# A change to a kernel

A Trainium2 kernel in Tile for eight cores. Each change is traced through the code before it is run; then its result is given, and at the end why.

## The inputs

From the reference program:

~~~python
D_MODEL = 1024
BATCH = 1
SEQ = 512
DEPTH = 1
GRID_W = 64
CTX_LEN = 256
D_CONV = 1024
CONV_WIDTH = 31
N_HEADS = 8
QK_NOPE = 128
QK_ROPE = 64
V_DIM = 128
Q_LORA = 384
KV_LORA = 256
ROPE_THETA = 10000.0
Q_BLOCK = 128
ATTN_SCALE = (QK_NOPE + QK_ROPE) ** -0.5
D_FF = ((8 * D_MODEL // 3 + 255) // 256) * 256
EPS = 1e-6
_OFF_Q = 2 * D_CONV
_OFF_KV = _OFF_Q + Q_LORA
_OFF_KR = _OFF_KV + KV_LORA
_OFF_GATE = _OFF_KR + QK_ROPE
D_IN = _OFF_GATE + 2 * D_MODEL
kernel_name = "hybrid_conformer_mla_dit_block"
_first_inputs = setup_float32
_narrow_inputs = setup_float32
~~~

The reference program's inputs, by name, type and shape, before any split over the cores:

~~~text
x: bfloat16 [1, 512, 1024]
c: bfloat16 [1, 1024]
ctx: bfloat16 [1, 256, 1024]
c_ctx: bfloat16 [1024]
w_mod: bfloat16 [1, 1024, 6144]
b_mod: bfloat16 [1, 6144]
g_mix: bfloat16 [1, 1024]
g_ffn: bfloat16 [1, 1024]
w_in: bfloat16 [1, 1024, 4800]
g_q: bfloat16 [1, 384]
g_kv: bfloat16 [1, 256]
w_uq: bfloat16 [1, 384, 1536]
w_ukv: bfloat16 [1, 256, 2048]
w_o_mla: bfloat16 [1, 1024, 1024]
w_dw: bfloat16 [1, 31, 1024]
b_dw: bfloat16 [1, 1024]
ln_g: bfloat16 [1, 1024]
ln_b: bfloat16 [1, 1024]
w_pw: bfloat16 [1, 1024, 1024]
w_out: bfloat16 [1, 1024, 1024]
w_13: bfloat16 [1, 1024, 5632]
w_2: bfloat16 [1, 2816, 1024]
g_final: bfloat16 [1024]
~~~

## The kernel

This version passes the check below.

~~~python
import numpy as np
import concourse.bass as bass
import concourse.tile as tile
from concourse import mybir
BF = mybir.dt.bfloat16
H = mybir.dt.float16
F32 = mybir.dt.float32
AF = mybir.ActivationFunctionType
OP = mybir.AluOpType
AX = mybir.AxisListType
G = [list(range(8))]
P = 128
EPS = 1e-6
SCALE = 192.0 ** -0.5
ALL = ("core_a", "core_b", "hbm")
def input_shard_spec():
    return {
        "x": (None, ("core_a", "core_b"), None), "ctx": (None, ("core_a", "core_b"), None),
        "b_dw": (None, ALL),
        "w_dw": (None, None, ALL), "w_uq": (None, None, ALL), "w_ukv": (None, None, ALL),
    }
def _tables():
    tok = np.arange(512)
    inv = 10000.0 ** (-np.arange(0, 32, 2, dtype=np.float64) / 32.0)
    ang = np.zeros((64, 512))
    sgn = np.zeros((64, 1))
    for i in range(64):
        pos = tok // 64 if i < 32 else tok % 64
        ang[i] = pos * inv[i % 16]
        sgn[i] = -1.0 if (i % 32) < 16 else 1.0
    cs = np.concatenate([np.cos(ang), np.sin(ang) * sgn], axis=0)
    perm = np.zeros((128, 128))
    for i in range(64):
        perm[i, i] = 1.0
        perm[i ^ 16, 64 + i] = 1.0
    dup = np.zeros((128, 128))
    for i in range(64):
        for a in (0, 64):
            for b in (0, 64):
                dup[a + i, b + i] = 1.0
    big = np.concatenate([np.eye(128), perm, dup, cs], axis=1).astype(np.float16)
    flags = np.zeros((8, 128, 4), np.float32)
    for r in range(8):
        m = 1.0 - r % 2
        flags[r, :, 0] = m
        flags[r, :, 1] = 1.0 - m
        flags[r, :, 2] = 1.0 / 384 if r % 2 == 0 else 1.0 / 256
    return big, flags.reshape(1024, 4)
def kernel(tc: tile.TileContext, ins: dict, outs: list) -> None:
    nc = tc.nc
    v, act, pe, gp, sp = nc.vector, nc.scalar, nc.tensor, nc.gpsimd, nc.sync
    from contextlib import ExitStack
    es = ExitStack()
    es.enter_context(nc.allow_non_contiguous_dma("strided weight slices"))
    es.enter_context(nc.allow_low_precision("16-bit activations"))
    big_np, flag_np = _tables()
    cdram = nc.inline_tensor(big_np, name="ctab")
    fdram = nc.inline_tensor(flag_np, name="ftab")
    pool = es.enter_context(tc.sbuf_pool(name="sb", bufs=1))
    share = {"wm01": "B", "h2E0": "B", "wag": "C", "h2E2": "C", "hxE": "A", "yE": "A",
             "wl": "E", "x1E": "E", "yn": "f0", "x2": "f0", "ye": "f1", "h2": "f1",
             "latEx": "L", "wm24": "L", "w2": "w2", "hE0": "kp", "hE1": "krr", "hE2": "kn", "hh0": "vv", "hh1": "xn", "hh2": "cn", "m1": "sg",
             "ot": "w_out", "accP": "m2", "accPb": "uc2", "tmp0": "f0", "tmp1": "f1", "tmp2": "xn", "tmp3": "cn", "riE": "ct", "h2E1": "xt", "h2s": "w_o_mla", "yE": "w_pw", "x1b": "diag"}
    def T(shape, dt, name):
        return pool.tile(shape, dt, name=name, tag=share.get(name, name))
    def xchg(dst, src, stream, pat="R p f -> S p R f", a2a=False):
        with tc.collective(replica_groups=G, shared_outs=[dst], sems=1, stream=stream) as cc:
            (recv,) = cc.sems
            kw = {"rearrange" if a2a else "repeat": pat}
            inc = cc.remote_dma_broadcast_einops(dst, src, remote_sem=recv, **kw)
            cc.wait_inc(recv, inc, acquire=[dst])
    class Group:
        def __init__(self, outs, stream):
            self.cm = tc.collective(replica_groups=G, shared_outs=outs, sems=len(outs), stream=stream)
            self.cc = self.cm.__enter__()
            self.sems = list(self.cc.sems)
        def send(self, dst, src, pat="R p f -> S p R f", a2a=False):
            kw = {"rearrange" if a2a else "repeat": pat}
            sem = self.sems.pop(0)
            inc = self.cc.remote_dma_broadcast_einops(dst, src, remote_sem=sem, **kw)
            self.cc.wait_inc(sem, inc, acquire=[dst])
        def close(self):
            self.cm.__exit__(None, None, None)
    A2A = "R p S f -> S p R f"
    row = lambda ap: ap.flatten().rearrange("(a b) -> a b", b=P)
    ms = tc.manual_schedule(engines={mybir.EngineType.PE, mybir.EngineType.Activation, mybir.EngineType.DVE, mybir.EngineType.SP, mybir.EngineType.Pool})
    es.enter_context(ms)
    I32 = mybir.dt.int32
    epst = T([P, 1], F32, "epst")
    c2 = T([P, 2, 8], BF, "c2")
    xt = T([P, 1024], BF, "xt")
    ct = T([64, 1024], BF, "ct")
    ctab = T([P, 896], H, "ctab")
    vecA = T([61, P], BF, "vecA")
    vecC = T([64, P], BF, "vecC")
    fl = T([P, 4], F32, "fl")
    ident, perm, dup, csq = ctab[:, 0:P], ctab[0:64, P:2 * P], ctab[:, 2 * P:3 * P], ctab[:, 384:896]
    sp.dma_start(out=xt[:], in_=ins["x"][0])
    act.dma_start(out=c2[:, 0, :], in_=ins["c"][0].rearrange("(p k) -> p k", p=P))
    act.dma_start(out=c2[:, 1, :], in_=ins["c_ctx"][:].rearrange("(p k) -> p k", p=P))
    act.dma_start(out=ct[:], in_=ins["ctx"][0])
    act.preload_act_table_set("natural_log_exp_and_others")
    pid = sp.partition_id()
    c_id = pid % 2
    wmv = ins["w_mod"][0].rearrange("(p k) c -> p k c", p=P)
    winv = ins["w_in"][0].rearrange("(k p) c -> p k c", p=P)
    wm01 = T([P, 8, 256], BF, "wm01")
    sp.dma_start(out=wm01[:], in_=wmv[:, :, bass.ds(pid * 256, 256)])
    sp.dma_start(out=vecA[0:48, :], in_=row(ins["b_mod"][:, :]))
    sp.dma_start(out=vecA[48:56, :], in_=row(ins["g_mix"][:, :]))
    sp.dma_start(out=vecA[56:59, :], in_=row(ins["g_q"][:, :]))
    sp.dma_start(out=vecA[59:61, :], in_=row(ins["g_kv"][:, :]))
    sp.dma_start(out=fl[:], in_=fdram[bass.ds(pid * P, P), :])
    wl = T([P, 8, 384], BF, "wl")
    for k in (0, 2):
        sp.dma_start(out=wl[:, k:k + 2], in_=winv[:, k:k + 2, bass.ds(2048 + c_id * 384, 384)])
    v.memset(epst[:], EPS)
    ones = T([P, P], BF, "ones")
    v.memset(ones[:], 1.0)
    ss = T([P, 2], F32, "ss")
    rs = T([P, 2], F32, "rs")
    v.memset(ss[:], 1.0)
    gt = T([P, 3], F32, "gt")
    v.memset(gt[:], 1.0)
    up = T([P, 542], BF, "up")
    gp.memset(up[:], 0.0)
    kp = T([P, 768], H, "kp")
    gp.memset(kp[64:128, 512:768], 0.0)
    pidv = v.partition_id()
    tv = pidv // 2
    cv = pidv % 2
    def rsqrt(dst, src, scale):
        act.activation(dst, src, AF.Ln, scale=scale, bias=epst[:])
        act.activation(dst, dst, AF.Exp, scale=-0.5)
    wz = T([P, 512], BF, "wz")
    v.memset(wz[:], 0.0)
    def warm(n, tag):
        w = pp.tile([P, 512], F32, name="wrm", tag=tag, bufs=1)
        for _ in range(n):
            pe.matmul(w[:], wz[:, 0:P], wz[:], start=True, stop=True)
    psA = tc.psum_pool(name="psA", bufs=1)
    pp = psA.__enter__()
    small = lambda shape, dt, name: pp.tile(shape, dt, name=name, tag="small", bufs=1)
    xn = T([P, 1024], H, "xn")
    cn = T([64, 1024], H, "cn")
    ce = T([P, 16], F32, "ce")
    c2f = c2[:].rearrange("p j k -> p (j k)")
    v.tensor_scalar(ce[:], c2f, -80.0, None, OP.max)
    act.activation(ce[:], ce[:], AF.Exp, scale=-1.0)
    act.dma_start(out=ctab[:], in_=cdram[:, :])
    v.scalar_tensor_tensor(xn[:], xt[:], 1.0, xt[:], OP.mult, OP.mult, accum_out=ss[:, 0:1])
    act.activation(rs[:, 0:1], ss[:, 0:1], AF.Ln, scale=1.0 / 1024, bias=epst[:])
    act.activation(rs[:, 0:1], rs[:, 0:1], AF.Exp, scale=-0.5)
    v.tensor_scalar(ce[:], ce[:], 1.0, None, OP.add)
    v.reciprocal(ce[:], ce[:])
    sc = T([P, 8, 2], BF, "sc")
    v.tensor_tensor(sc[:].rearrange("p k j -> p j k"), ce[:].rearrange("p (j k) -> p j k", j=2), c2[:], OP.mult)
    act.activation(cn[:], ct[:], AF.Square, accum_out=ss[0:64, 1:2])
    act.activation(rs[:, 1:2], ss[:, 1:2], AF.Ln, scale=1.0 / 1024, bias=epst[:])
    act.activation(rs[:, 1:2], rs[:, 1:2], AF.Exp, scale=-0.5)
    v.tensor_scalar(xn[:], xt[:], rs[:, 0:1], None, OP.mult)
    v.tensor_copy(wl[0:1, 4, 0:1], xn[0:1, 0:1])
    sp.dma_start(out=wl[:, 4:8], in_=winv[:, 4:8, bass.ds(2048 + c_id * 384, 384)])
    wag = T([P, 2, 8, P], BF, "wag")
    for i in (1, 0):
        sp.dma_start(out=wag[:, i], in_=winv[:, :, bass.ds(i * 1024 + pid * P, P)])
    warm(4, "lp0")
    mp = small([P, 4], F32, "mp")
    for h in range(2):
        for k in range(8):
            pe.matmul(mp[:, 2 * h:2 * h + 2], wm01[:, k, h * P:(h + 1) * P], sc[:, k, :], start=(k == 0), stop=(k == 7))
    md = T([P, 4], F32, "md")
    v.tensor_copy(md[:], mp[:])
    mdE = T([P, 8, 4], F32, "mdE")
    xchg(mdE[:], md[:], "m")
    v.tensor_scalar(cn[:], ct[:], rs[0:64, 1:2], None, OP.mult)
    sp.dma_start(out=vecC[0:31, :], in_=ins["w_dw"][0])
    sp.dma_start(out=vecC[31:32, :], in_=ins["b_dw"][:, :])
    for i, n in enumerate(["g_ffn", "ln_g", "ln_b"]):
        act.dma_start(out=vecC[32 + 8 * i:40 + 8 * i, :], in_=row(ins[n][:, :]))
    act.dma_start(out=vecC[56:64, :], in_=row(ins["g_final"][:]))
    idb = T([P, P], BF, "idb")
    v.tensor_copy(idb[:], ident)
    xTp = [pp.tile([P, 4, P], H, name=f"xTp{i}") for i in range(2)]
    cTp = [pp.tile([P, 5 - 2 * i, 64], H, name=f"cTp{i}") for i in range(2)]
    for k in range(8):
        pe.transpose(xTp[k // 4][:, k % 4, :], xn[:, k * P:(k + 1) * P], ident)
    vpA = small([P, 61], BF, "vpA")
    pe.transpose(vpA[:], vecA[:], idb[0:61, 0:61])
    vA = T([P, 61], F32, "vA")
    v.tensor_copy(vA[:], vpA[:])
    warm(2, "lp1")
    for k in range(8):
        pe.transpose(cTp[k // 5][:, k % 5, :], cn[:, k * P:(k + 1) * P], ctab[0:64, 0:64])
    warm(2, "lp2")
    b1 = T([P, 8], F32, "b1")
    v.tensor_scalar(b1[:], vA[:, 8:16], 1.0, None, OP.add)
    mdv = mdE[:].rearrange("p r (h j) -> p (r h) j", h=2)
    bc2 = lambda ap: ap.unsqueeze(2).broadcast_to([P, 8, 2])
    tA = T([P, 8, 2], F32, "tA")
    tB = T([P, 8, 2], F32, "tB")
    v.tensor_tensor(tA[:], mdv[:, 8:16, :], bc2(b1[:]), OP.add)
    v.tensor_tensor(tB[:], mdv[:, 0:8, :], bc2(vA[:, 0:8]), OP.add)
    v.tensor_tensor(tA[:], tA[:], bc2(vA[:, 48:56]), OP.mult)
    wuq = T([P, 3, 192], BF, "wuq")
    wukv = T([P, 2, 256], BF, "wukv")
    hx = T([P, 8, 192], H, "hx")
    hxo = T([P, 512], H, "hxo")
    hxE = T([P, 8, 512], H, "hxE")
    wg = T([P, 8, 256], BF, "wg")
    mod_v = lambda out, src, k, j: v.tensor_scalar(out, src, tA[:, k, j:j + 1], tB[:, k, j:j + 1], OP.mult, OP.add)
    mod_a = lambda out, src, k, j: act.activation(out, src, AF.Identity, scale=tA[:, k, j:j + 1], bias=tB[:, k, j:j + 1])
    gr = Group([hxE[:, :, 0:256], hxE[:, :, 256:512]], "h")
    def own_half(i):
        v.tensor_copy(hxo[:, 256 * i:256 * i + 256].rearrange("p (k f) -> p k f", k=4), hx[:, 4 * i:4 * i + 4, bass.ds(cv * 64, 64)])
        gr.send(hxE[:, :, 256 * i:256 * i + 256], hxo[:, 256 * i:256 * i + 256])
    for k in range(4):
        mod_v(hx[:, k, 0:128], xTp[0][:, k, :], k, 0)
        mod_a(hx[:, 4 + k, 0:128], xTp[1][:, k, :], 4 + k, 0)
    own_half(0)
    for k in range(5):
        mod_v(hx[:, k, 128:192], cTp[0][:, k, :], k, 1)
        if k < 3:
            mod_a(hx[:, 5 + k, 128:192], cTp[1][:, k, :], 5 + k, 1)
        if k == 1:
            own_half(1)
    gr.close()
    for w in (wuq[0:1, 0, 0:1], wukv[0:1, 0, 0:1], wg[0:1, 0, 0:1]):
        v.tensor_copy(w, hxo[0:1, 511:512])
    sp.dma_start(out=wukv[:], in_=ins["w_ukv"][0].rearrange("(k p) c -> p k c", p=P))
    sp.dma_start(out=wuq[:], in_=ins["w_uq"][0].rearrange("(k p) c -> p k c", p=P))
    sp.dma_start(out=wg[:, 0:4], in_=winv[:, 0:4, bass.ds(2752 + pid * 256, 256)])
    gs = T([P, 3], F32, "gs")
    v.tensor_copy(gt[:, 0:2], vA[:, 59:61])
    v.tensor_scalar(gt[:], gt[:], fl[:, 1:2], None, OP.mult)
    v.scalar_tensor_tensor(gs[:], vA[:, 56:59], fl[:, 0:1], gt[:], OP.mult, OP.add)
    hxv = hxE[:].rearrange("p r (k f) -> p k r f", k=8)
    lps = [pp.tile([P, 192], F32, name=f"lp{j}", tag=f"lp{j}") for j in range(3)]
    for k in (0, 1, 5, 2, 6, 3, 4, 7):
        for j in range(3):
            pe.matmul(lps[j][:], wl[:, k, j * P:(j + 1) * P], hx[:, k, :], start=(k == 0), stop=(k == 7))
    xrp = pp.tile([P, 8, P], BF, name="xrp", tag="cTp1")
    for k in range(8):
        pe.transpose(xrp[:, k, :], xt[:, k * P:(k + 1) * P], idb[:])
    lsq = T([P, 3, 192], BF, "lsq")
    act.activation(lsq[:, 0, :], lps[0][:], AF.Square)
    act.activation(lsq[:, 1, :], lps[1][:], AF.Square)
    act.activation(lsq[:, 2, :], lps[2][:], AF.Square, scale=fl[:, 0:1])
    lsp = small([P, 192], F32, "lsp")
    for j in range(3):
        pe.matmul(lsp[:], ones[:], lsq[:, j, :], start=(j == 0), stop=(j == 2))
    lr = T([P, 192], F32, "lr")
    lrh = T([P, 192], H, "lrh")
    lr2 = T([P, 192], H, "lr2")
    act.activation(lr[:], lsp[:], AF.Ln, scale=fl[:, 2:3], bias=epst[:])
    act.activation(lrh[:], lr[:], AF.Exp, scale=-0.5)
    lg = T([P, 3, 192], H, "lg")
    for j in range(3):
        v.tensor_scalar(lg[:, j, :], lps[j][:], gs[:, j:j + 1], None, OP.mult)
    latx = T([P, 3, 128], H, "latx")
    latc = T([P, 3, 64], H, "latc")
    latEx = T([P, 8, 384], H, "latEx")
    latEc = T([P, 8, 192], H, "latEc")
    v.tensor_scalar(lr2[:], lrh[:], fl[:, 0:1], fl[:, 1:2], OP.mult, OP.add)
    gr = Group([latEx[:], latEc[:]], "l")
    for dst, e, c0, c1 in ((latx, latEx, 0, 128), (latc, latEc, 128, 192)):
        v.tensor_tensor(dst[:, 0:2, :], lg[:, 0:2, c0:c1], lrh[:, c0:c1].unsqueeze(1).broadcast_to([P, 2, c1 - c0]), OP.mult)
        v.tensor_tensor(dst[:, 2, :], lg[:, 2, c0:c1], lr2[:, c0:c1], OP.mult)
        gr.send(e[:], dst[:].rearrange("p j f -> p (j f)"))
    gr.close()
    us = T([P, 8, 128], BF, "us")
    attE = T([P, 8, 64], BF, "attE")
    gE = T([P, 8, 128], H, "gE")
    md2E = T([P, 32], F32, "md2E")
    gr = Group([us[:, :, 0:64], md2E[:].rearrange("p (r f) -> p r f", r=8), attE[:], gE[:]], "c")
    lvx = latEx[:].rearrange("p (t g) (j f) -> p g j t f", g=2, j=3)
    lvc = latEc[:].rearrange("p (t g) (j f) -> p g j t f", g=2, j=3)
    act.preload_act_table_set("exp_and_others")
    wsq = {n: T([P, 8, 1024], BF, n) for n in ("w_o_mla", "w_pw", "w_out")}
    wm24 = T([P, 8, 512], BF, "wm24")
    w13 = T([P, 8, 2, 384], BF, "w13")
    w2 = T([P, 22, 512], BF, "w2")
    f0 = nc.s_assert_within(pid * 384 - ((pid + 1) // 8) * 256, 0, 2432)
    pieces = {"wg": (wg[0:1, 4, 0:1], wg[:, 4:8], winv[:, 4:8, bass.ds(2752 + pid * 256, 256)]),
              "m24a": (wm24[0:1, 0, 0:1], wm24[:, 0:4], wmv[:, 0:4, bass.ds(2048 + pid * 512, 512)]),
              "m24b": (wm24[0:1, 4, 0:1], wm24[:, 4:8], wmv[:, 4:8, bass.ds(2048 + pid * 512, 512)])}
    for a_, n in (("o", "w_o_mla"), ("p", "w_pw"), ("t", "w_out")):
        wv = ins[n][0].rearrange("(k p) c -> p k c", p=P)
        for i in range(4):
            pieces[f"{a_}{i}"] = (wsq[n][0:1, 2 * i, 0:1], wsq[n][:, 2 * i:2 * i + 2, :], wv[:, 2 * i:2 * i + 2, :])
    w13v = ins["w_13"][0].rearrange("(k p) (h c) -> p k h c", p=P, h=2)
    for i, (k0, k1) in enumerate(((0, 4), (4, 6), (6, 8))):
        for h in range(2):
            pieces[f"f{2 * i + h}"] = (w13[0:1, k0, h, 0:1], w13[:, k0:k1, h, :], w13v[:, k0:k1, h, bass.ds(f0, 384)])
    w2v = ins["w_2"][0].rearrange("(t p) c -> p t c", p=P)
    for m in range(3):
        for i, ts in enumerate((slice(m, m + 10, 3), slice(m + 12, m + 19, 3))):
            for h in range(2):
                pieces[f"d{4 * m + 2 * i + h}"] = (w2[0:1, ts.start, h * 256:h * 256 + 1], w2[:, ts, h * 256:h * 256 + 256],
                                                  w2v[:, ts, bass.ds(c_id * 256 + h * 512, 256)])
    for h in range(2):
        pieces[f"d{12 + h}"] = (w2[0:1, 21, h * 256:h * 256 + 1], w2[:, 21, h * 256:h * 256 + 256], w2v[:, 21, bass.ds(c_id * 256 + h * 512, 256)])
    g, dst, sr = pieces.pop("o1")
    for k in range(2):
        pieces[f"o1{'ab'[k]}"] = (wsq["w_o_mla"][0:1, 2 + k, 0:1], dst[:, k], sr[:, k])
    def load(src, names, gates=9):
        for i, n in enumerate(names.split()):
            g, dst, sr = pieces.pop(n)
            if i < gates:
                v.tensor_copy(g, src)
            sp.dma_start(out=dst, in_=sr)
    load(latc[0:1, 0, 0:1], "wg p0")
    xres = T([P, 8, 64], BF, "xres")
    v.tensor_copy(xres[:], xrp[:, :, bass.ds(cv * 64, 64)])
    gps = pp.tile([P, 512], F32, name="gps", tag="xTp0")
    aps = pp.tile([P, 512], F32, name="aps", tag="xTp1")
    sg = T([P, 512], F32, "sg")
    sgt = T([P, 8, 2, 64], H, "sgt")
    for w, p in ((wag[:, 1], gps), (wag[:, 0], aps)):
        for k in range(8):
            pe.matmul(p[:], w[:, k, :], hxv[:, k], start=(k == 0), stop=(k == 7))
        if p is gps:
            vpC = small([P, 64], BF, "vpC")
            pe.transpose(vpC[:], vecC[:], idb[0:64, 0:64])
            act.activation(sg[:], gps[:], AF.Tanh, scale=0.5)
    vC = T([P, 64], F32, "vC")
    v.tensor_copy(vC[:], vpC[:])
    hw = T([P, 31], F32, "hw")
    v.tensor_scalar(hw[:], vC[:, 0:31], 0.5, None, OP.mult)
    lnh = T([P, 16], F32, "lnh")
    v.tensor_scalar(lnh[:], vC[:, 40:56], 0.5, None, OP.mult)
    wur = T([P, 3, 128], BF, "wur")
    v.tensor_copy(wur[:, :, 0:64], wuq[:, :, 128:192])
    for s in range(2):
        for h in range(2):
            d0, s0 = 64 + s * 32 + h * 16, 128 + s * 32 + (1 - h) * 16
            v.tensor_copy(wur[:, :, d0:d0 + 16], wuq[:, :, s0:s0 + 16])
    diag = T([P, 31, P], BF, "diag")
    TA, TD = range(19, 27), range(27, 31)
    for j in range(19):
        if j % 3 == 2:
            act.activation(diag[:, j, :], idb[:], AF.Copy, scale=hw[:, j:j + 1])
        else:
            (gp if j % 3 == 0 and j < 12 else v).tensor_scalar(diag[:, j, :], idb[:], hw[:, j:j + 1], None, OP.mult)
    v.scalar_tensor_tensor(up[:, 15:527], sg[:], 1.0, aps[:], OP.add, OP.mult)
    psA.__exit__(None, None, None)
    psB = tc.psum_pool(name="psB", bufs=1, reuse_waits="tile")
    pp = psB.__enter__()
    PS = lambda: pp.tile([P, 512], F32, name="ps", tag="ps", bufs=2)
    PSS = lambda: pp.tile([P, 1024], F32, name="S", tag="S", bufs=2)
    accP = T([P, 512], F32, "accP")
    accPb = T([P, 512], BF, "accPb")
    tmps = [T([P, 512], F32, f"tmp{i}") for i in range(4)]
    def prod(i):
        j = TA[i]
        act.activation((accP if i == 0 else tmps[i % 4])[:], up[:, j:j + 512], AF.Copy, scale=hw[:, j:j + 1])
        if i:
            gp.tensor_tensor((accPb if i == 7 else accP)[:], accP[:], tmps[i % 4][:], OP.add)
    for i in range(3):
        prod(i)
    cps = []
    def conv(j0, j1):
        for j in range(j0, j1):
            pe.matmul(cps[0][:], diag[:, j, :], up[:, j:j + 512], start=(j == 0), stop=False)
    qn = T([P, 512], H, "qn")
    qr = T([P, 512], H, "qr")
    kn = T([P, 768], H, "kn")
    krr = T([P, 768], H, "krr")
    vv = T([P, 6, P], H, "vv")
    ckv = T([P, 2, 256], H, "ckv")
    p0 = PS()
    pe.matmul(p0[:], perm, lvx[0:64, 1, 2, :, :], start=True, stop=True)
    v.tensor_tensor(kp[:, 0:512], p0[:], csq, OP.mult)
    load(kp[0:1, 0:1], "p1")
    p3 = PS()
    for j in range(3):
        pe.matmul(p3[:], wur[:, j, :], lvx[:, 0, j, :, :], start=(j == 0), stop=(j == 2))
    v.scalar_tensor_tensor(qr[:], p3[:], SCALE, csq, OP.mult, OP.mult)
    v.tensor_copy(kp[0:64, 512:768].rearrange("p (t f) -> p t f", t=4), lvc[0:64, 1, 2, :, :])
    p1 = PSS()
    for j in range(2):
        pe.matmul(p1[:, 0:512], wukv[:, j, 0:128], lvx[:, 1, j, :, :], start=(j == 0), stop=(j == 1))
    for j in range(2):
        pe.matmul(p1[:, 512:768], wukv[:, j, 0:128], lvc[:, 1, j, :, :], start=(j == 0), stop=(j == 1))
    act.activation(kn[:], p1[:, 0:768], AF.Copy)
    prod(3)
    p5 = PSS()
    pe.matmul(p5[:, 0:512], dup, kp[:, 0:512], start=True, stop=True)
    pe.matmul(p5[:, 512:768], dup, kp[:, 512:768], start=True, stop=True)
    p2 = PS()
    for j in range(3):
        pe.matmul(p2[:], wuq[:, j, 0:128], lvx[:, 0, j, :, :], start=(j == 0), stop=(j == 2))
    act.activation(qn[:], p2[:], AF.Copy, scale=SCALE)
    v.tensor_copy(krr[:, 0:512], p5[:, 0:512])
    v.tensor_copy(krr[:, 512:768], p5[:, 512:768])
    v.tensor_copy(ckv[:].rearrange("p j (t f) -> p j t f", t=4), lvc[:, 1, 0:2, :, :])
    load(qr[0:1, 0:1], "p2 p3")
    cps.append(pp.tile([P, 512], F32, name="cp", tag="cp"))
    p6 = PSS()
    for t in range(6):
        for j in range(2):
            lhs = lvx[:, 1, j, t, :] if t < 4 else ckv[:, j, (t - 4) * P:(t - 3) * P]
            pe.matmul(p6[:, t * P:(t + 1) * P], lhs, wukv[:, j, 128:256], start=(j == 0), stop=(j == 1))
    act.activation(vv[:].rearrange("p t d -> p (t d)"), p6[:, 0:768], AF.Copy)
    gps2 = {}
    def gates(h, k0, k1):
        if k0 == 0:
            gps2[h] = pp.tile([P, 512], F32, name="gp", tag="cp") if h == 2 else PSS()
        for k in range(k0, k1):
            pe.matmul(gps2[h][:, 0:512], wg[:, k, h * P:(h + 1) * P], hxv[:, k], start=(k == 0), stop=(k == 7))
    def sigm(h):
        act.activation(sgt[:, :, h, :], gps2[h][:, 0:512].rearrange("p (s f) -> p s f", s=8), AF.Tanh, scale=0.5)
    accD = T([P, 512], F32, "accD")
    def tap(eng, acc, j, first):
        if first:
            eng.tensor_scalar(acc[:], up[:, j:j + 512], hw[:, j:j + 1], None, OP.mult)
        else:
            eng.scalar_tensor_tensor(acc[:], up[:, j:j + 512], hw[:, j:j + 1], acc[:], OP.mult, OP.add)
    att = T([P, 512], BF, "att")
    nm = T([P, 4], F32, "nm")
    sm = T([P, 4], F32, "sm")
    Ss, prs, pTs = {}, {}, {}
    def scores(t):
        qs = slice(t * P, (t + 1) * P)
        S = Ss[t] = PSS()
        for n0, n1 in ((0, 512), (512, 768)):
            pe.matmul(S[:, n0:n1], qn[:, qs], kn[:, n0:n1], start=True, stop=False)
            pe.matmul(S[:, n0:n1], qr[:, qs], krr[:, n0:n1], start=False, stop=True)
    def smax(t):
        v.reduce_max(nm[:, t:t + 1], Ss[t][:, 0:768], axis=AX.X, negate=True)
        prs[t] = pool.tile([P, 768], H, name="pr", tag="pr", bufs=3)
        act.activation(prs[t][:], Ss[t][:, 0:768], AF.Exp, bias=nm[:, t:t + 1], accum_out=sm[:, t:t + 1])
    def snorm(t):
        v.reciprocal(sm[:, t:t + 1], sm[:, t:t + 1])
        v.tensor_scalar(prs[t][:], prs[t][:], sm[:, t:t + 1], None, OP.mult)
    def trans(t):
        pT = pp.tile([P, 6, P], H, name="pT", tag="pT", bufs=1)
        for j in range(6):
            pe.transpose(pT[:, j, :], prs[t][:, j * P:(j + 1) * P], ident)
        pTs[t] = pool.tile([P, 6, P], H, name="pTs", tag="pTs", bufs=2)
        act.activation(pTs[t][:], pT[:], AF.Copy)
    os = {}
    def values(t, part=None):
        if part is not True:
            os[t] = PS()
            for j in range(6):
                pe.matmul(os[t][:, 0:P], vv[:, j, :], pTs[t][:, j, :], start=(j == 0), stop=(j == 5))
        if part is not False:
            v.tensor_copy(att[:, t * P:(t + 1) * P], os[t][:, 0:P])
    B64 = lambda ap, n=8: ap.unsqueeze(1).broadcast_to([P, n, 64])
    K2 = [slice(0, 4), slice(4, 8)]
    uc = T([P, 512], BF, "uc")
    mean = T([P, 64], F32, "mean")
    msq = T([P, 64], F32, "msq")
    var = T([P, 64], F32, "var")
    rstd = T([P, 64], F32, "rstd")
    yn = T([P, 8, 64], F32, "yn")
    ye = T([P, 8, 64], F32, "ye")
    yv = T([P, 8, 64], BF, "yv")
    lnk = lambda c, i: lnh[:, c + 4 * i:c + 4 * i + 4].unsqueeze(2).broadcast_to([P, 4, 64])
    def ln_step(n, i):
        b, op = ((B64(rstd[:], 4), OP.mult), (lnk(0, i), OP.mult), (lnk(8, i), OP.add))[n]
        v.tensor_tensor(yn[:, K2[i]], yn[:, K2[i]], b, op)
    prod(4)
    scores(0)
    smax(0)
    scores(1)
    prod(5)
    load(nm[0:1, 0:1], "m24a")
    smax(1)
    load(nm[0:1, 1:2], "m24b")
    prod(6)
    conv(0, 6)
    tap(v, accD, TD[0], True)
    tap(v, accD, TD[1], False)
    scores(2)
    snorm(0)
    load(sm[0:1, 0:1], "o0")
    prod(7)
    act.preload_act_table_set("natural_log_exp_and_others")
    smax(2)
    conv(6, 11)
    snorm(1)
    load(sm[0:1, 1:2], "o1a", 1)
    tap(v, accD, TD[2], False)
    tap(v, accD, TD[3], False)
    conv(11, 19)
    pe.matmul(cps[0][:], idb[:], accPb[:], start=False, stop=True)
    v.scalar_tensor_tensor(uc[:], cps[0][:], vC[:, 31:32], accD[:], OP.add, OP.add)
    gr.send(us[:, :, 0:64], uc[:].rearrange("p (s f) -> p s f", s=8), A2A, True)
    load(uc[0:1, 0:1], "o1b o2 o3", 1)
    trans(0)
    scores(3)
    smax(3)
    trans(1)
    values(0)
    snorm(2)
    mp2 = PS()
    for q in range(4):
        for k in range(8):
            pe.matmul(mp2[:, q:q + 1], wm24[:, k, q * P:(q + 1) * P], sc[:, k, 0:1], start=(k == 0), stop=(k == 7))
    md2 = T([P, 4], F32, "md2")
    v.tensor_tensor(us[:, :, 64:128], us[:, :, 0:64], us[:, :, 0:64], OP.mult)
    load(us[0:1, 0, 64:65], "t0 t1 t2")
    stp = PS()
    for k in range(8):
        pe.matmul(stp[:, 0:128], ones[:], us[:, k, :], start=(k == 0), stop=(k == 7))
    v.tensor_scalar(mean[:], stp[:, 0:64], 1.0 / 1024, None, OP.mult)
    v.tensor_tensor(msq[:], mean[:], mean[:], OP.mult)
    v.scalar_tensor_tensor(var[:], stp[:, 64:128], 1.0 / 1024, msq[:], OP.mult, OP.subtract)
    v.tensor_scalar(var[:], var[:], 0.0, None, OP.max)
    for i in range(2):
        gp.tensor_tensor(yn[:, K2[i]], us[:, K2[i], 0:64], B64(mean[:], 4), OP.subtract)
    rsqrt(rstd[:], var[:], 1.0)
    gates(0, 0, 8)
    values(1)
    trans(2)
    act.preload_act_table_set("exp_and_others")
    snorm(3)
    trans(3)
    values(2)
    gates(1, 0, 8)
    v.tensor_copy(md2[:], mp2[:, 0:4])
    for n in range(3):
        for i in range(2):
            ln_step(n, i)
    values(3, False)
    for i in range(2):
        act.activation(ye[:, K2[i]], yn[:, K2[i]], AF.Tanh)
        v.scalar_tensor_tensor(yv[:, K2[i]], ye[:, K2[i]], 1.0, yn[:, K2[i]], OP.add, OP.mult)
    values(3, True)
    gr.send(attE[:], att[:].rearrange("p (s f) -> p s f", s=8), A2A, True)
    sigm(0)
    sigm(1)
    gr.send(gE[:], sgt[:].rearrange("p s h f -> p s (h f)"), A2A, True)
    load(sgt[0:1, 7, 1, 63:64], "t3 f0 f1")
    act.preload_act_table_set("natural_log_exp_and_others")
    gr.send(md2E[:].rearrange("p (r f) -> p r f", r=8), md2[:])
    gr.close()
    def proj(w, rhs, ms, alloc=None):
        p = (alloc or PS)()
        for i, m in enumerate(ms):
            for k in range(8):
                pe.matmul(p[:, i * 64:(i + 1) * 64], w[:, k, m * P:(m + 1) * P], rhs[:, k, :], start=(k == 0), stop=(k == 7))
        return p[:, 0:len(ms) * 64].rearrange("p (m f) -> p m f", f=64)
    gv = gE[:].rearrange("p r (h f) -> p (r h) f", h=2)
    m1 = T([P, 8, 64], F32, "m1")
    m2 = T([P, 8, 64], F32, "m2")
    mg = T([P, 8, 64], BF, "mg")
    yc = proj(wsq["w_pw"], yv, range(8), PSS)
    v.scalar_tensor_tensor(m2[:], gv[:, 0:8, :], 1.0, yc, OP.add, OP.mult)
    load(m2[0:1, 0, 0:1], "f2 f3 f4 f5", 1)
    for k0, k1 in ((0, 4), (4, 6), (6, 8)):
        ks = slice(k0, k1)
        ym = proj(wsq["w_o_mla"], attE, range(k0, k1), PSS if k0 == 0 else PS)
        v.scalar_tensor_tensor(m1[:, ks], gv[:, 8 + k0:8 + k1, :], 1.0, ym, OP.add, OP.mult)
        v.tensor_tensor(mg[:, ks], m2[:, ks], m1[:, ks], OP.add)
    mod = T([P, 32], F32, "mod")
    v.tensor_tensor(mod[:], md2E[:], vA[:, 16:48], OP.add)
    mx2 = T([P, 8], F32, "mx2")
    v.tensor_scalar(mx2[:], mod[:, 0:8], 0.5, None, OP.mult)
    A2 = T([P, 8], F32, "A2")
    v.scalar_tensor_tensor(A2[:], mod[:, 16:24], 1.0, vC[:, 32:40], OP.add, OP.mult)
    x1 = T([P, 8, 64], F32, "x1")
    x1q = T([P, 8, 64], BF, "x1q")
    sh = T([P, 8], BF, "sh")
    v.tensor_copy(sh[:], mod[:, 8:16])
    QS = [(0, 4), (4, 6), (6, 8)]
    hb = [T([P, (k1 - k0) * 64], BF, f"hb{i}") for i, (k0, k1) in enumerate(QS)]
    h2E = [T([P, 8, (k1 - k0) * 64], BF, f"h2E{i}") for i, (k0, k1) in enumerate(QS)]
    riE = T([P, 8, 64], F32, "riE")
    gr = Group([e[:] for e in h2E] + [riE[:]], "x0")
    for i, (k0, k1) in enumerate(QS):
        n = k1 - k0
        xo = (PSS if i < 2 else PS)()
        pe.matmul(xo[:, 0:n * 64], wz[:, 0:P], wz[:, 0:n * 64], start=True, stop=False)
        for k in range(8):
            for m in range(k0, k1):
                pe.matmul(xo[:, (m - k0) * 64:(m - k0 + 1) * 64], wsq["w_out"][:, k, m * P:(m + 1) * P], mg[:, k, :], start=False, stop=(k == 7 and m == k1 - 1))
        for k in range(k0, k1):
            c = slice((k - k0) * 64, (k - k0 + 1) * 64)
            v.scalar_tensor_tensor(x1[:, k], xo[:, c], mx2[:, k:k + 1], xres[:, k], OP.mult, OP.add)
            act.activation(hb[i][:, c], x1[:, k], AF.Copy, scale=A2[:, k:k + 1])
        gr.send(h2E[i][:], hb[i][:])
    act.activation(x1q[:], x1[:], AF.Square)
    bws = pp.tile([P, 12], F32, name="bw", tag="cp")
    bwh = T([P, 6], F32, "bwh")
    bwS = T([P, 6], F32, "bwS")
    MC = [(0, 128), (128, 256), (256, 384)]
    def bias(i):
        for m, (m0, m1_) in enumerate(MC):
            for h in range(2):
                c = 6 * i + 2 * m + h
                for k in range(4 * i, 4 * i + 4):
                    pe.matmul(bws[:, c:c + 1], w13[:, k, h, m0:m1_], sh[:, k:k + 1], start=(k % 4 == 0), stop=(k % 4 == 3))
    bias(0)
    warm(4, "pT")
    bias(1)
    v.tensor_copy(bwh[:], bws[:, 0:6])
    v.tensor_tensor(bwS[:], bwh[:], bws[:, 6:12], OP.add)
    rp = PS()
    for k in range(8):
        pe.matmul(rp[:, 0:64], ones[:], x1q[:, k, :], start=(k == 0), stop=(k == 7))
    ri = T([P, 64], F32, "ri")
    rsqrt(ri[:], rp[:, 0:64], 1.0 / 1024)
    gr.send(riE[:], ri[:])
    gr.close()
    load(ri[0:1, 0:1], "d0 d1 d2 d3 d4 d5 d6 d7", 1)
    x1b = T([P, 4, 2, 256], BF, "x1b")
    act.preload_act_table(AF.Silu)
    for t in range(4):
        act.activation(x1b[:, t].rearrange("p c (h f) -> p c h f", h=2), x1[:].rearrange("p (h c j) f -> p c h (j f)", h=2, c=2), AF.Copy)
    psB.__exit__(None, None, None)
    psC = tc.psum_pool(name="psC", bufs=1, reuse_waits="tile")
    pp = psC.__enter__()
    ab = {m: [pp.tile([P, 512], F32, name=f"ab{m}{h}", tag=f"b{2 * m + h}") for h in range(2)] for m in (2, 0, 1)}
    rvs = [h2E[i][:].rearrange("p r (k f) -> p k r f", k=k1 - k0) for i, (k0, k1) in enumerate(QS)]
    h2s = T([P, 8, 8, 64], BF, "h2s")
    def hidden(m):
        m0, m1_ = MC[m]
        steps = [(h, k) for h in range(2) for k in range(8)] if m == 2 else [(h, k) for i in range(3) for h in range(2) for k in range(*QS[i])]
        for h, k in steps:
            i = (k >= 4) + (k >= 6)
            pe.matmul(ab[m][h][0:m1_ - m0, :], w13[:, k, h, m0:m1_], h2s[:, k] if m == 2 else rvs[i][:, k - QS[i][0]],
                      start=(k == 0), stop=(k == 7))
    rif = riE[:].rearrange("p r f -> p (r f)")
    def scaled(eng, ks):
        for k in ks:
            i = (k >= 4) + (k >= 6)
            eng.tensor_tensor(h2s[:, k], rvs[i][:, k - QS[i][0]], riE[:], OP.mult)
    hidden(0)
    hidden(1)
    scaled(v, (0, 1))
    scaled(gp, (4, 5, 6, 7))
    hE = [T([P, 8, 128], BF, f"hE{m}") for m in range(3)]
    x1E = T([P, 8, 256], BF, "x1E")
    gr = Group([hE[0][:], hE[1][:], x1E[:], hE[2][:]], "x1")
    for m, (m0, m1_) in enumerate(MC):
        n = m1_ - m0
        ta = pool.tile([P, 512], F32, name="ta", tag="accD", bufs=1)
        tb = pool.tile([P, 512], F32, name="tb", tag="m2", bufs=1)
        sa = pool.tile([P, 512], BF, name="sa", tag="sa", bufs=1)
        if m < 2:
            v.tensor_tensor(ta[0:n], ab[m][0][0:n, :], rif[0:n], OP.mult)
            v.tensor_tensor(tb[0:n], ab[m][1][0:n, :], rif[0:n], OP.mult)
        else:
            ta, tb = ab[m]
        act.activation(sa[0:n], ta[0:n, :], AF.Silu, bias=bwS[0:n, 2 * m:2 * m + 1])
        hh = T([P, 4, 2, 128], BF, f"hh{m}")
        r4 = lambda ap: ap.rearrange("p (t f) -> p t f", t=4)
        v.scalar_tensor_tensor(hh[0:n, :, 0, :], r4(tb[0:n, :]), bwS[0:n, 2 * m + 1:2 * m + 2], r4(sa[0:n]), OP.add, OP.mult)
        v.tensor_copy(hh[0:n, :, 1, :], hh[0:n, :, 0, :])
        gr.send(hE[m][0:n], hh[0:n].rearrange("p t c f -> p (t c) f"), A2A, True)
        if m == 0:
            load(hh[0:1, 0, 1, 0:1], "d8 d9 d10 d11 d12 d13", 1)
            scaled(v, (2, 3))
            hidden(2)
        if m == 1:
            gr.send(x1E[:], x1b[:].rearrange("p t c f -> p (t c) f"), A2A, True)
        if m == 2:
            act.preload_act_table_set("natural_log_exp_and_others")
    gr.close()
    x1P = T([P, 2, 4, 64], BF, "x1P")
    v.tensor_copy(x1P[:].rearrange("p c k f -> p c (k f)"), x1E[:, bass.ds(2 * tv, 2), :])
    m5s = T([P, 4], F32, "m5s")
    gf = T([P, 4], F32, "gf")
    v.tensor_copy(m5s[:].rearrange("p (h j) -> p h j", h=2), mod[:, 24:32].rearrange("p (h e) -> p h e", h=2)[:, :, bass.ds(2 * cv, 2)])
    v.tensor_copy(gf[:].rearrange("p (h j) -> p h j", h=2), vC[:, 56:64].rearrange("p (h e) -> p h e", h=2)[:, :, bass.ds(2 * cv, 2)])
    z = [pp.tile([P, P], F32, name=f"z{j}", tag=f"b{j}") for j in range(4)]
    TILES = [range(7), range(8), (0, 1, 2, 3, 4, 5, 7)]
    def down(j, m0, m1_):
        for m in range(m0, m1_):
            for r in TILES[m]:
                t = 3 * r + m if r < 7 else 19 + m
                pe.matmul(z[j][:], w2[:, t, j * P:(j + 1) * P], hE[m][:, r, :], start=(t == 0), stop=(m == 2 and r == 7))
    x2 = T([P, 4, P], F32, "x2")
    x2q = T([P, 4, P], BF, "x2q")
    yf = T([P, 4, P], BF, "yf")
    s1p = pp.tile([P, 1], F32, name="s1p", tag="s1p")
    yp = [pp.tile([P, n, P], BF, name=f"yp{i}", tag=t) for i, (n, t) in enumerate(((1, "yp"), (1, "b4"), (1, "b5"), (1, "b0")))]
    ys = T([P, 512], BF, "ys")
    yE = T([P, 8, 512], BF, "yE")
    s1 = T([P, 1], F32, "s1")
    s1E = T([P, 8, 1], F32, "s1E")
    gr = Group([yE[:, :, 0:P], yE[:, :, P:2 * P], s1E[:], yE[:, :, 2 * P:3 * P], yE[:, :, 3 * P:]], "x2")
    def resid(j):
        v.scalar_tensor_tensor(x2[:, j].rearrange("p (c f) -> p c f", c=2), z[j][:].rearrange("p (c f) -> p c f", c=2),
                               m5s[:, j:j + 1], x1P[:, :, j, :], OP.mult, OP.add)
    def scale(j):
        act.activation(yf[:, j], x2[:, j], AF.Copy, scale=gf[:, j:j + 1])
    def square(j):
        if j < 3:
            gp.tensor_tensor(x2q[:, j], x2[:, j], x2[:, j], OP.mult)
        else:
            act.activation(x2q[:, j], x2[:, j], AF.Square)
    def sums(j):
        pe.matmul(s1p[:], x2q[:, j], ones[:, 0:1], start=(j == 0), stop=(j == 3))
    def turn(j):
        pe.transpose(yp[j][:, 0, :], yf[:, j], idb[:])
        v.tensor_copy(ys[:, j * P:(j + 1) * P], yp[j][:, 0, :])
    def send(j):
        gr.send(yE[:, :, j * P:(j + 1) * P], ys[:, j * P:(j + 1) * P])
    for j, m in ((0, 0), (1, 0), (0, 1), (1, 1), (2, 0), (2, 1), (3, 0), (0, 2)):
        down(j, m, m + 1)
    resid(0)
    scale(0)
    square(0)
    down(3, 1, 2)
    down(1, 2, 3)
    resid(1)
    turn(0)
    send(0)
    scale(1)
    square(1)
    down(2, 2, 3)
    resid(2)
    scale(2)
    square(2)
    down(3, 2, 3)
    resid(3)
    turn(1)
    send(1)
    square(3)
    scale(3)
    for j in range(3):
        sums(j)
    turn(2)
    sums(3)
    v.tensor_copy(s1[:], s1p[:])
    gr.send(s1E[:], s1[:])
    send(2)
    turn(3)
    send(3)
    gr.close()
    fr = T([P, 4], F32, "fr")
    v.reduce_sum(fr[:], s1E[:].rearrange("p (t c) o -> p t (c o)", c=2), axis=AX.X)
    rsqrt(fr[:], fr[:], 1.0 / 1024)
    ot = T([P, 4, 1024], BF, "ot")
    ov = outs[0][0].rearrange("(t p) d -> p t d", p=P)
    for i in range(2):
        c = slice(256 * i, 256 * i + 256)
        d = slice(512 * i, 512 * i + 512)
        for t in (0, 3, 1, 2):
            src = yE[:, 2 * t:2 * t + 2, c]
            dst = ot[:, t, d].rearrange("p (c f) -> p c f", c=2)
            if t == 3:
                act.activation(dst, src, AF.Copy, scale=fr[:, t:t + 1])
            else:
                v.tensor_scalar(dst, src, fr[:, t:t + 1], None, OP.mult)
        for t in (0, 1, 3, 2):
            sp.dma_start(out=ov[:, t, d], in_=ot[:, t, d])
    psC.__exit__(None, None, None)
    es.close()
~~~

## The check

Each version is built for the chip and then run in the instruction-level simulator with its race detector on. The run must end, and the outputs must be finite and agree with the reference within bounds. A version can fail by a data race, a semaphore race, a deadlock, NaN or inf, wrong values, a read of memory that it has not written, or a refusal by the build. The simulator fills memory that was never written with NaN and refuses most reads of bytes that still belong to an earlier tile. Tile gives a tile its slot at its first write; tiles of one tag take their slots in the order in which the code first writes them, while other ready work may be reordered; a deadlock over slots is found when the kernel is built. The race detector takes semaphore waits and drains, with what follows from them, as order. Queue order serves between TensorE's matmuls and transposes, except in the row-tile case below; on another engine it does not order a compute instruction's write after an earlier compute instruction's read, whatever the distance. It also counts as data races, when nothing orders them, two engines on one PSUM bank and 32-partition quadrant, reads included; two matmuls from different row tiles of one tiling mode into one bank and quadrant; and two Pool instructions in which different Q7 cores both read or both write the same 16 partitions, the cores being counted from each operand's start partition. A wait on an engine's compute instruction covers its earlier compute instructions. Most reads of SBUF or PSUM bytes last written under another tensor's name are refused, padding included.

## Change 1, to the kernel above

~~~diff
--- before.py
+++ after.py
@@ -336,8 +336,8 @@
             d0, s0 = 64 + s * 32 + h * 16, 128 + s * 32 + (1 - h) * 16
             v.tensor_copy(wur[:, :, d0:d0 + 16], wuq[:, :, s0:s0 + 16])
     diag = T([P, 31, P], BF, "diag")
-    TA, TD = range(19, 27), range(27, 31)
-    for j in range(19):
+    TA, TD = range(20, 27), range(27, 31)
+    for j in range(20):
         if j % 3 == 2:
             act.activation(diag[:, j, :], idb[:], AF.Copy, scale=hw[:, j:j + 1])
         else:
@@ -355,7 +355,7 @@
         j = TA[i]
         act.activation((accP if i == 0 else tmps[i % 4])[:], up[:, j:j + 512], AF.Copy, scale=hw[:, j:j + 1])
         if i:
-            gp.tensor_tensor((accPb if i == 7 else accP)[:], accP[:], tmps[i % 4][:], OP.add)
+            gp.tensor_tensor((accPb if i == 6 else accP)[:], accP[:], tmps[i % 4][:], OP.add)
     for i in range(3):
         prod(i)
     cps = []
@@ -476,7 +476,6 @@
     scores(2)
     snorm(0)
     load(sm[0:1, 0:1], "o0")
-    prod(7)
     act.preload_act_table_set("natural_log_exp_and_others")
     smax(2)
     conv(6, 11)
@@ -484,7 +483,7 @@
     load(sm[0:1, 1:2], "o1a", 1)
     tap(v, accD, TD[2], False)
     tap(v, accD, TD[3], False)
-    conv(11, 19)
+    conv(11, 20)
     pe.matmul(cps[0][:], idb[:], accPb[:], start=False, stop=True)
     v.scalar_tensor_tensor(uc[:], cps[0][:], vC[:, 31:32], accD[:], OP.add, OP.add)
     gr.send(us[:, :, 0:64], uc[:].rearrange("p (s f) -> p s f", s=8), A2A, True)
@@ -500,11 +499,15 @@
         for k in range(8):
             pe.matmul(mp2[:, q:q + 1], wm24[:, k, q * P:(q + 1) * P], sc[:, k, 0:1], start=(k == 0), stop=(k == 7))
     md2 = T([P, 4], F32, "md2")
+    gates(0, 0, 2)
     v.tensor_tensor(us[:, :, 64:128], us[:, :, 0:64], us[:, :, 0:64], OP.mult)
     load(us[0:1, 0, 64:65], "t0 t1 t2")
     stp = PS()
     for k in range(8):
         pe.matmul(stp[:, 0:128], ones[:], us[:, k, :], start=(k == 0), stop=(k == 7))
+    snorm(3)
+    trans(2)
+    values(1)
     v.tensor_scalar(mean[:], stp[:, 0:64], 1.0 / 1024, None, OP.mult)
     v.tensor_tensor(msq[:], mean[:], mean[:], OP.mult)
     v.scalar_tensor_tensor(var[:], stp[:, 64:128], 1.0 / 1024, msq[:], OP.mult, OP.subtract)
@@ -512,23 +515,22 @@
     for i in range(2):
         gp.tensor_tensor(yn[:, K2[i]], us[:, K2[i], 0:64], B64(mean[:], 4), OP.subtract)
     rsqrt(rstd[:], var[:], 1.0)
-    gates(0, 0, 8)
-    values(1)
-    trans(2)
+    gates(0, 2, 8)
     act.preload_act_table_set("exp_and_others")
-    snorm(3)
     trans(3)
-    values(2)
-    gates(1, 0, 8)
-    v.tensor_copy(md2[:], mp2[:, 0:4])
+    values(2, False)
+    gates(1, 0, 4)
     for n in range(3):
         for i in range(2):
             ln_step(n, i)
+    values(2, True)
     values(3, False)
+    gates(1, 4, 8)
     for i in range(2):
         act.activation(ye[:, K2[i]], yn[:, K2[i]], AF.Tanh)
         v.scalar_tensor_tensor(yv[:, K2[i]], ye[:, K2[i]], 1.0, yn[:, K2[i]], OP.add, OP.mult)
     values(3, True)
+    v.tensor_copy(md2[:], mp2[:, 0:4])
     gr.send(attE[:], att[:].rearrange("p (s f) -> p s f", s=8), A2A, True)
     sigm(0)
     sigm(1)
~~~

### Trace

1. The hunks in order.
 - `TA` becomes 20..26 (7 taps) and the diag loop covers 0..19; it touches `diag`, `hw`, `idb`.
 - `prod`: the last add into `accPb` moves from i == 7 to i == 6.
 - `prod(7)` is removed.
 - `conv(11, 20)` replaces `conv(11, 19)`; it touches PSUM tag "cp".
 - `gates(0, 0, 2)` is placed before the `us` square, taking tag "S".
 - `snorm(3)`, `trans(2)`, `values(1)` move to just after the `stp` matmuls; they touch "pr", "pT", "pTs", and tag "ps".
 - `gates(0, 2, 8)` takes the place of the full call. `values(2)` is split in two, `gates(1)` is split 0..4 and 4..8, and the `md2` copy moves behind `values(3, True)`.

2. Tap counts. `diag` is `[P, 31, P]`. The loop's first trip j=0 goes to Pool, j=2 to ACT, j=10 to DVE (10 % 3 = 1), and the new last trip j=19 has 19 % 3 = 1, hence DVE. So `diag[:, 19]` is written before `conv(11, 20)` reads it. `TA[0]` = 20 and `TA[6]` = 26; `TD` is 27..30. The sets 0..19, 20..26, 27..30 make 31 taps, each used once. The widest read is `up[:, 30:542]`, inside 542 columns. Operands are of the kinds already used, SBUF to SBUF.

3. Does any `prod` call still name i = 7? The remaining calls are 0, 1, 2, then 3, 4, 5 and 6. `prod(6)` uses `tmps[2]` and reads `accP` after the add of i=5, writing `accPb`. It precedes `pe.matmul(cps[0][:], idb[:], accPb[:], ...)`. The sum of taps 20..26 is complete in `accPb`. `tmps[3]` was last used at i=3. This closes; the group on "cp" still starts at j == 0 and stops at the `accPb` matmul.

4. Tag "S", two slots of two banks. First writes run p1, p5, p6, S0, S1, S2, S3, gate 0, gate 1, yc. At `gates(0, 0, 2)` the live tiles can be S2 and S3. S2 is released by `smax(2)`, whose `reduce_max` and Exp come before the `uc` send in the code, so gate 0 gets that slot. Gate 1 needs S3's release, given by `smax(3)`, also earlier. `gates(1, 4, 8)` finishes before `sigm(1)`. The start flag is at k == 0 only, and each gate has its own bank, so the interleaving of other matmuls does not clear its bits. `wg` was loaded in two pieces well earlier. Closed.

5. Tags "pr" and "pTs". `snorm(3)` reads `sm[:, 3:4]` and `prs[3]` from `smax(3)`, earlier. `trans(2)` needs `snorm(2)`, earlier as well. pTs has two slots: pTs0 and pTs1 are live; pTs2 takes pTs0's slot, whose last reader is `values(0)`, earlier. `trans(3)` then needs pTs1 released by the matmuls of `values(1)`, which stand before it in PE order. "pT" has one slot and ACT copies it each time. No cycle in these three on their own.

6. Tag "ps": `name="ps", tag="ps", bufs=2`. The first writes are now p0, p3, p2, os[0], mp2, stp, os[1], os[2], os[3]. p0, p3 and p2 are read out long before. os[0] is released by its copy in `values(0)`. Then:
 - mp2 is written by 32 matmuls. Its only reader is `v.tensor_copy(md2[:], mp2[:, 0:4])`, now after `values(3, True)`.
 - stp is written by 8 matmuls into the slot left by os[0] or p2. Its readers are `v.tensor_scalar(mean[:], stp[:, 0:64], ...)` and the `var` line reading `stp[:, 64:128]`.
 At this point both slots are held: one by mp2, one by stp.

7. Which slot can os[1] have? `values(1)` calls `os[t] = PS()` and its first matmul comes straight after `trans(2)`, before `mean` and `var` in the code. It needs the release of mp2 or of stp.
 - Release of stp: needs `mean` and `var` on DVE.
 - Release of mp2: needs the `md2` copy on DVE.
 DVE's written order from there is: `snorm(3)`, `v.tensor_copy(att[:, 128:256], os[1][:, 0:P])`, `mean`, `msq`, `var`, ..., `md2` copy. The `att` copy waits for the last os[1] matmul. That matmul waits for a slot. Both releases sit behind the `att` copy on the same queue, and the Trainium skill states that the VectorE queue is strict FIFO. The cycle is PE os[1] matmul -> DVE release -> DVE `att` copy -> PE os[1] matmul.

8. Could the old order have had the same shape? There `mean` and `var` came before `values(1)`, so stp's slot was free; os[1] took it, and os[2] took it again after the `att` copy, while mp2 kept the other until the `md2` copy. So one slot sufficed then. The move of `values(1)` in front of the stp readers is what removes that slot.

9. Could the scheduler move `mean` ahead of the `att` copy? `tc.manual_schedule(engines={PE, Activation, DVE, SP, Pool})` names all five engines, DVE among them, so the written order is what is asked for; its body is not printed. If ready work were pulled forward, `mean` and `var` would be ready without os[1], and the cycle would vanish. The splits such as `values(3, False)` / `values(3, True)` suggest that the written order on DVE and PE is kept. This leaves a modest doubt.

10. Remaining places. `values(2, False)` then `values(2, True)` before `values(3, False)`: with mp2 holding one slot, os[2] and os[3] share the other in turn, and the os[2] copy precedes the os[3] matmuls. `md2` is still written before `gr.send(md2E..., md2[:])`. `att` columns are all written before the `attE` send. The `ye` Tanh and `yv` lines keep their order behind `ln_step`. No value fault was met here.

11. Weighing: taps, gates, transposes and sends close. The one fault is at `values(1)`: three "ps" tiles, mp2, stp and os[1], must be live with two slots, and both releases stand behind the consumer of the third on DVE. With the written order this holds for any choice between the two slots, and a deadlock over slots is found when the kernel is built. The forecast is a deadlock over the slots of tag "ps".

Verdict before the run: it deadlocks (chance of passing: 9 in 100).

### Result

The version deadlocked.

~~~text
concourse.bass_interp.DeadlockException: Deadlock detected!
Tile ps_712 (needed by I-713, InstMatmult from kernel.py::447) is waiting for a slot of tag 'ps' (without tag= or offset=, a tile's tag is its name) of pool 'psB' (bufs=2); all of that tag's slots are held by ps_648, ps_692.
If the tiles on a line above must be live at the same time, raise bufs= for their tag or give some of them another tag.
Core 0, ins I-714, InstMatmult from kernel.py::447 deadlocked waiting for instruction I-713, InstMatmult from kernel.py::447 to start in instruction I-714
Core 0, ins I-715, InstMatmult from kernel.py::447 deadlocked waiting for instruction I-714, InstMatmult from kernel.py::447 to start in instruction I-715
Core 0, ins I-719, InstTensorCopy from kernel.py::449 deadlocked waiting for instruction I-718, InstMatmult from kernel.py::447 to complete in instruction I-719
Core 0, ins I-720, InstTensorScalarPtr from kernel.py::511 deadlocked waiting for instruction I-719, InstTensorCopy from kernel.py::449 to start in instruction I-720
Core 0, ins I-721, InstTensorTensor from kernel.py::512 deadlocked waiting for instruction I-720, InstTensorScalarPtr from kernel.py::511 to complete in instruction I-721
Core 0, ins I-722, InstTensorScalarPtr from kernel.py::513 deadlocked waiting for instruction I-721, InstTensorTensor from kernel.py::512 to complete in instruction I-722
Core 0, ins I-722, InstTensorScalarPtr from kernel.py::513 deadlocked waiting for instruction I-720, InstT
~~~

## Trying a fix

Steps 6 and 7 found this fault. `ps_712` at line 447 is os[1]; the holders `ps_648` and `ps_692` are mp2 and stp. I-719 at line 449 is its `att` copy, in front of I-720, `mean`, at line 511. `values(1)` must follow the `var` reader.

~~~diff
--- before.py
+++ after.py
@@ -508,5 +508,4 @@
     snorm(3)
     trans(2)
-    values(1)
     v.tensor_scalar(mean[:], stp[:, 0:64], 1.0 / 1024, None, OP.mult)
     v.tensor_tensor(msq[:], mean[:], mean[:], OP.mult)
@@ -516,4 +515,5 @@
         gp.tensor_tensor(yn[:, K2[i]], us[:, K2[i], 0:64], B64(mean[:], 4), OP.subtract)
     rsqrt(rstd[:], var[:], 1.0)
+    values(1)
     gates(0, 2, 8)
     act.preload_act_table_set("exp_and_others")
~~~

`mean` and `var` now stand before the `att` copy on DVE and need nothing from os[1], so stp's slot comes free for it. os[2] and os[3] then share that slot while mp2 keeps the other. `trans(3)` still follows `values(1)`, so a pTs slot is released in time. The early `snorm(3)`, `trans(2)` and split gates stay. No tile is added. A fault hidden behind the deadlock remains possible, but the recount of the tags S, pr and pT finds none. Chance of passing: 92 in 100.

The patched version passed the check.

The run confirms that the cycle over "ps" is gone; it was not made on a chip. The patch cures the fault and gives up one part of the change, `values(1)` ahead of the `stp` readers. "`values(1)` must follow the `var` reader" is too strong: the `md2` copy ahead of `values(1)` would free mp2's slot instead, though no run tested it. The other hunks passed together and none is proven alone.

## Why change 1 failed

Tiles that must live at once need that many slots in their tag, and on an engine held to its written order the releases that could give a waiting tile its slot cannot all stand behind the reader of that tile. The rule comes from the message, whose chain shows that the written order held on the vector engine. Before the change the `mean` and `var` lines stood ahead of `values(1)`, so stp's slot came free while mp2 kept the other.

On a chip. The build stops while the instructions are being ordered, so no program exists and nothing reaches a chip.

The trace in hindsight. The forecast was right. Steps 6 and 7 decided it, and both hold. Step 9's doubt, whether the scheduler could pull `mean` forward, is settled: in the message the `mean` instruction waits for the `att` copy to start. Step 6's "the slot left by os[0] or p2" leaves open which slot stp takes; the finding does not turn on it. The patched version keeps mp2 in "ps" and passes, which agrees with step 8: one free slot serves os[1], os[2] and os[3] in turn.

To carry over. When a block that allocates from a tag is moved ahead of the readers of another tile of that tag, count the tiles live at that point against the tag's slots. If the slots are all held, check whether every release stands behind the new tile's own reader on an in-order engine.
